# A change to a kernel

A Trainium2 kernel in raw Bass. Each change is traced through the code before it is run; then its result is given, and at the end why.

## The inputs

From the reference program:

~~~python
D_MODEL = 1024
BATCH = 1
SEQ = 256
DEPTH = 2
PLE_DIM = 256
MLA_HEADS = 8
MLA_NOPE = 64
MLA_ROPE = 32
MLA_V = 64
MLA_QK = MLA_NOPE + MLA_ROPE
MLA_Q_LORA = 384
MLA_KV_LORA = 128
ROPE_THETA = 10000.0
Q_BLOCK = 128
FNET_GROUPS = 4
GQA_Q_HEADS = 8
GQA_KV_HEADS = 2
GQA_GROUP = GQA_Q_HEADS // GQA_KV_HEADS
GQA_HEAD_DIM = 64
WINDOW = 128
WIN_BLOCK = 128
FFN_DIM = -(-8 * D_MODEL // (3 * 256)) * 256
RMS_EPS = 1e-6
IN_SPLITS = (MLA_Q_LORA, MLA_KV_LORA, MLA_ROPE,
             GQA_Q_HEADS * GQA_HEAD_DIM, GQA_KV_HEADS * GQA_HEAD_DIM, GQA_KV_HEADS * GQA_HEAD_DIM,
             D_MODEL, D_MODEL, D_MODEL)
IN_COLS = sum(IN_SPLITS)
N_HEADS = 16
HEAD_DIM = 64
ATTN_DIM = N_HEADS * HEAD_DIM
ROT_DIM = HEAD_DIM // 4
ROPE_THETA_2 = 500000.0
D_FF = 2816
FFN_RESIDUAL_WEIGHT = 0.5
N_A_LAYERS = DEPTH // 2
N_B_LAYERS = DEPTH - N_A_LAYERS
DILATION_PAIRS = ((128, 1), (512, 4), (2048, 16))
MOBA_BLOCK = 256
MOBA_TOPK = 3
MOBA_Q_CHUNK = 32
def setup_inputs(seed=0):
    out = dict(first_inputs(seed))
    for name, value in second_inputs(seed + 1).items():
        if name != "x":
            out[name + "_2"] = value
    return out
def setup_inputs(seed=0):
    import zlib
    import numpy as np
    out = dict(_drawn_inputs(seed))
    spreads = {}
    factors = {'mla_q_norm': 3.635,
     'gqa_sink': 5.743,
     'ffn1_norm_2': 8.0,
     'mix_norm_2': 8.0,
     'ffn2_norm_2': 8.0,
     'kv_norm_2': 8.0,
     'final_norm_2': 2.727}
    for name, (base, spread) in spreads.items():
        noise = np.random.default_rng([zlib.crc32(name.encode()), seed]).standard_normal(out[name].shape)
        drawn = base * np.exp(spread * noise) if base else spread * noise
        out[name] = __import__('jax').numpy.asarray(drawn.astype(out[name].dtype))
    for name, factor in factors.items():
        out[name] = (out[name] * factor).astype(out[name].dtype)
    return out
~~~

## The kernel

This version passes the check below. Parts that the changes do not touch are left out, as marked.

~~~python
import math
from contextlib import ExitStack
import numpy as np
import concourse.bass as bass
from concourse import mybir
P = 128
S = 256
T = S // P
D = 1024
DT = D // P
DEPTH = 2
PLE = 256
EPS = 1e-6
# ... lines 14 to 28 left out
CH = 256
# ... lines 30 to 46 left out
U_OUT, U_PROJ, U_FFN, U_PGATE, UNITS1 = 30, 34, 35, 68, 72
# ... lines 48 to 53 left out
HF_Z, HF_UQ, HF_UKV, HF_F, HF_GB, HF_BB, HF_GA, HF_BA, HF_GC, HF_BC, HF_OUT, HF_PROJ, HF_DOWN, HF_PG = (
    0, 6, 10, 12, 24, 28, 32, 34, 36, 38, 40, 42, 44, 46)
HALF2 = runs(("v", 2), ("a", 8), ("v", 2), ("v", 2), ("a", 2), ("v", 2), ("a", 6), ("v", 2), ("v", 2))
TURN1 = runs(("v", 4), ("v", 2), ("a", 2), ("v", 2), ("a", 4), ("v", 4), ("a", 16), ("v", 2),
             ("v", 4), ("v", 4), ("v", 2 * NCH), ("v", 4))
TN_MIX, TN_C, TN_QC, TN_KC, TN_Q, TN_K, TN_HEAD, TN_P, TN_MERGE, TN_FFN, TN_HID, TN_PLE = (
# ... lines 60 to 65 left out
CLASSES = {
    "half": (HALF1, HALF2),
    "turn": (TURN1, TURN2),
# ... lines 69 to 73 left out
WARM_SHORT, WARM_LONG = 8, 12
AHEAD_ONE, AHEAD_TWO = 6, 3
BASE = 1
BY_DMA = ("landed", "gain_in", "aux_in")
PER_LAYER = dict(
    landed=32 * UNITS1 // SLOTS, hi=UNITS1, lo=UNITS1,
    half_done=len(HALF1), turn_done=len(TURN1), score_done=2 * H1, gu_done=2 * NCH, pair_done=H1,
    half_hi=3 * FGROUPS, turn_hi=TURN1.count("v") - 6, pair_hi=H1,
# ... lines 82 to 88 stand in the diff
        PER_LAYER[f"{_c}_read_{_e}"] = _one.count(_e)
PER_CHUNK = dict(landed=32, hi=3, lo=3, used=2, gu_done=2, gu_read_v=2, turn_done=2, turn_hi=2,
                 turn_read_v=2, silu=2)
def unit_ends():
# ... lines 93 to 100 left out
    def ffn(gu, hf):
        out = [*plain(1), ("gu_done", gu + 2)]
        for c in range(1, NCH):
            out += [*plain(1), ("gu_done", gu + 2 * c + 2), *plain(1)]
        return [*out, ("half_done", hf + 2)]
    one = []
# ... lines 107 to 112 left out
    for units, hf in ((4, HF_GA), (2, HF_BA), (4, HF_GC), (2, HF_BC),
                      (4, HF_OUT), (1, HF_PROJ)):
        one += wide(units, hf)
    one += ffn(0, HF_DOWN) + wide(4, HF_PG)
    assert len(one) == UNITS1
# ... lines 118 to 120 left out
    two = ffn(0, 0) + wide(4, 2) + wide(4, 4) + values(6) + wide(4, 10)
    two += ffn(2 * NCH, 12) + wide(4, 14) + ffn(4 * NCH, 16)
    two += wide(4, 18) + values(20) + wide(4, 24) + ffn(6 * NCH, 26)
    return one, two, per_layer
ENDS1, ENDS2, PER_LAYER["used"] = unit_ends()
class Place:
# ... lines 127 to 129 left out
    def at(self, name, n):
        key = {"landed": "landed", "gain_in": "gain_in"}.get(name.rstrip("0123456789"), name)
        per = PER_LAYER[key]
        if self.layer is None:
# ... lines 134 to 136 left out
        else:
            assert DEPTH == 2
            v = self.layer * (per + n)
        if self.chunk is not None:
            v = v + self.chunk * PER_CHUNK[key]
        return v if key in BY_DMA else v + BASE
    def read(self, cls, k):
        one, two = CLASSES[cls]
        if self.layer is None and k >= 0:
# ... lines 146 to 150 left out
    def end_of(self, u):
        if self.layer is None and u >= 0:
# ... lines 153 to 156 left out
        return name, n - PER_LAYER[name]
def two_blocks(nc, A, out):
    ctx = ExitStack()
    with ctx:
# ... lines 161 to 174 left out
        hid_hi = sb("hid_hi", [P, CH // P, S], F32R)
        hid_lo = sb("hid_lo", [P, CH // P, S], F32R)
# ... lines 177 to 182 left out
        stat = sb("stat", [P, 16, 2])
        soft = sb("soft", [P, 5, 4, 2])
        sink = sb("sink", [P, H1])
        half_pow = sb("half_pow", [P, 1])
        eps = sb("eps", [P, 1])
# ... lines 188 to 219 left out
        with block2:
# ... lines 221 to 223 left out
            k2 = b2("k2", [P, T, D])
# ... lines 225 to 227 left out
            o2_hi = b2("o2_hi", [P, DT, S], F32R)
            o2_lo = b2("o2_lo", [P, DT, S], F32R)
# ... lines 230 to 242 left out
        counted = [sem(name) for name in PER_LAYER if name not in BY_DMA]
# ... lines 244 to 261 left out
        def _(sp):
            w = Place()
            def load(u, parts):
                sp.wait_ge(sem("lo"), w.at("lo", u - SLOTS + 1))
                assert len(parts) == 2
# ... lines 267 to 307 left out
            with sp.Fori(0, DEPTH) as li:
# ... lines 309 to 337 left out
                wide(U_PROJ, "w_ple_proj", li, 0)
                ffn_units(U_FFN, ("w_ffn_gate", "w_ffn_up", "w_ffn_down"), li)
# ... lines 340 to 361 left out
            def shared(k0, kts, n0, cols):
                return A["kv_w_2"][k0 * P:(k0 + kts) * P, n0:n0 + cols].rearrange("(k p) n -> p k n", p=P)
            for j in range(4):
                v = u_view(raw, u + j, 2, D)
                load(u + j, [(v[:, k:k + 1, :], shared(2 * j + k, 1, 0, D)) for k in range(2)])
# ... lines 367 to 371 left out
            for i in range(4):
                v = u_view(raw, u + 4 + i, 4, D // 2)
                load(u + 4 + i, [(v[:, k:k + 2, :], shared(4 * (i % 2) + k, 2, D + i // 2 * (D // 2), D // 2))
# ... lines 375 to 384 left out
        def _(pe):
# ... lines 386 to 392 left out
            def unit_there(u):
                pe.wait_ge(sem("lo"), w.at("lo", u + 1))
            def product(outs, hi, lo, whs, wls, start, stop):
                for o, a in zip(outs, whs):
                    nc.tensor.matmul(o, hi, a, start=start, stop=False)
                for o, a in zip(outs, wls):
                    nc.tensor.matmul(o, hi, a, start=False, stop=False)
                for o, a in zip(outs, whs):
                    last = nc.tensor.matmul(o, lo, a, start=False, stop=stop)
                return last
            def turn(k, src, n, rows=P, dst=None):
# ... lines 404 to 408 left out
            def stay_warm(k, n):
                free_before("turn", k)
                for _ in range(n):
                    nc.tensor.transpose(ps[:, 2 + k % 2, 0:P], ident[:, :], ident[:, :])
            def rows(k, name, n, src=None, ahead=AHEAD_TWO):
                src = ht if src is None else src
                turned = [False, False]
                def turn_tile(t):
                    if not turned[t]:
                        turned[t] = True
                        pe.wait_ge(sem(name), w.at(name, n + t + 1))
                        for g in range(2):
                            turn(k + 2 * t + g, lambda j: src[:, t, (4 * g + j) * P:(4 * g + j + 1) * P], 4)
                def ready(t, kt):
                    if kt in (0, ahead):
                        turn_tile(0 if (t, kt) == (0, 0) else 1)
                    if kt % 4 == 0:
                        was_read("turn", k + 2 * t + kt // 4)
                return ready, turn_tile
            def wide_job(u, units, hf, hi, lo, ready=None, late=None):
                for j0 in range(0, units, 2):
                    for t in range(T):
                        for j in range(j0, min(j0 + 2, units)):
                            if t == 0:
                                unit_there(u + j)
                            if j == 0:
                                free_before("half", hf + t)
                            if late and (j, t) == (units - 1, T - 1):
                                late()
                            vh, vl = u_view(whi, u + j, 2, D), u_view(wlo, u + j, 2, D)
                            for k in range(2):
                                kt = 2 * j + k
                                if ready is not None:
                                    ready(t, kt)
                                outs = [ps[:, 4 + 2 * t + n, :] for n in range(2)]
                                last = product(outs, hi[:, kt, t * P:(t + 1) * P], lo[:, kt, t * P:(t + 1) * P],
                                               [vh[:, k, n * 512:(n + 1) * 512] for n in range(2)],
                                               [vl[:, k, n * 512:(n + 1) * 512] for n in range(2)],
                                               j == 0 and k == 0, j == units - 1 and k == 1)
                            if j == units - 1:
                                last.then_inc(sem("half_done"), 1)
                            elif t == T - 1:
                                last.then_inc(sem("used"), 1)
            def ffn(u, gu, tn, hf, ready, between=None):
                def gate_up(u, gu, ready=None):
                    def tile(t, units=range(2)):
                        if 0 in units:
                            free_before("gu", gu + t)
                        for j in units:
# ... lines 458 to 460 left out
                            for k in range(4):
                                kt = 4 * j + k
                                if ready is not None:
# ... lines 464 to 476 left out
                def down(u, tn, tiles=range(T), start=False, stop=False, between=None):
                    unit_there(u)
                    hi, lo = (tail[:, 0], tail[:, 1]) if stop else (hid_hi, hid_lo)
                    vh, vl = u_view(whi, u, 2, D), u_view(wlo, u, 2, D)
                    for t in tiles:
# ... lines 482 to 484 left out
                        for k in range(2):
                            if k == 1 and between is not None:
                                between()
                            outs = [ps[:, 4 + 2 * t + n, :] for n in range(2)]
                            last = product(outs, hi[:, k, t * P:(t + 1) * P], lo[:, k, t * P:(t + 1) * P],
# ... lines 490 to 521 left out
                down(u + 3, tn, tiles=(1,), stop=True, between=between)
            def head(i, sc, tn, q, k, v, causal):
                rows = q[0].shape[0]
# ... lines 525 to 581 left out
            def attend_beside(heads, others):
                n = len(heads)
                assert len(others) == n
# ... lines 585 to 596 left out
            def layer1():
                ready, turn_first = rows(TN_MIX, "h_ready", 0, ahead=AHEAD_ONE)
                turn_first(0)
# ... lines 600 to 698 left out
                def half_job(i, hi, lo, tiles=range(T)):
# ... lines 700 to 702 left out
                    for t in tiles:
# ... lines 704 to 706 left out
                        for k in range(4):
                            last = product([ps[:, 4 + 2 * t, :]], hi[:, 4 * j + k, t * P:(t + 1) * P],
                                           lo[:, 4 * j + k, t * P:(t + 1) * P],
# ... lines 710 to 730 left out
                wide_job(U_GATE_A, 4, HF_GA, act_hi, act_lo, after_heads)
                wide_job(U_BR_A, 2, HF_BA, co_hi, co_lo)
                wide_job(U_GATE_C, 4, HF_GC, act_hi, act_lo)
                pe.wait_ge(sem("aux_in"), w.at("aux_in", 32))
                for t in range(T):
                    turn(TN_P + t, lambda j: probT[:, 0, t, j * P:(j + 1) * P], PLE // P)
                merged, turn_merged = rows(TN_MERGE, "h_ready", 2)
                wide_job(U_BR_C, 2, HF_BC, oc_hi, oc_lo, late=lambda: turn_merged(0))
# ... lines 739 to 747 stand in the diff
                pe.sem_inc(s, BASE)
            pe.wait_ge(s_ident, 2)
            with pe.Fori(0, DEPTH) as li:
# ... lines 751 to 754 left out
            def h_rows(ahead=AHEAD_TWO):
                nonlocal tn, hr
                hr += 2
                tn += 4
                return rows(tn - 4, "h_ready", hr - 2, ahead=ahead)
            def ffn_here(ready):
                nonlocal u, gu, tn, hf
                u0, gu0, tn0, hf0 = u, gu, tn, hf
                u, gu, tn, hf = u + UNITS_FFN, gu + 2 * NCH, tn + 2 * NCH, hf + 2
                if tn == len(TURN2):
                    ffn(u0, gu0, tn0, hf0, ready)
                    return None
# ... lines 767 to 775 stand in the diff
                base = tn
                tn += 4
                def turn_heads(e):
# ... lines 779 to 783 left out
            def beside(steps, ready=None):
                def call(t, kt):
                    if ready is not None:
# ... lines 787 to 799 left out
            def value_block(c, j, t, hi, lo, steps=None):
# ... lines 801 to 806 left out
                for k in range(4):
# ... lines 808 to 810 left out
                    last = product([ps[:, 4 + 2 * t, :]], hi[:, kt, t * P:(t + 1) * P], lo[:, kt, t * P:(t + 1) * P],
# ... lines 812 to 816 left out
            def output_block(p, pair, tiles=range(T)):
# ... lines 818 to 823 left out
                for t in tiles:
                    if p == 0:
                        free_before("half", hf + t)
                    last = product([ps[:, 4 + 2 * t + n, :] for n in range(2)],
                                   o2_hi[:, p, t * P:(t + 1) * P], o2_lo[:, p, t * P:(t + 1) * P],
# ... lines 829 to 834 left out
            def mix(heads, pair, hi, lo, steps):
                nonlocal u, hf
                ready, turn_rows = h_rows(AHEAD_ONE)
                for j in range(2):
                    for t in range(T):
                        value_block(0, j, t, hi, lo, steps)
                values, uv, uo, ho = hf, u, u + 4, hf + 2 * T
                def value_late(j, t):
                    nonlocal u, hf
                    u, hf = uv, values
                    value_block(1, j, t, hi, lo)
# ... lines 846 to 863 left out
            ready = ffn_here(h_rows(AHEAD_ONE)[0])
            wide_here(act_hi, act_lo, ready)
            turn_q, last_q = head_turner("q_ready", 1, q2)
            wide_here(act_hi, act_lo, beside({(0, 4 + e): lambda e=e: turn_q(e) for e in range(4)}))
            turn_k, last_k = head_turner("k_ready", 1, k2)
# ... lines 869 to 873 left out
            def beside_values(turner):
                steps = {(0, 0, 1 + e): lambda e=e: turner(e) for e in range(2)}
                steps.update({(1, 0, 2 + e): lambda e=e: turner(2 + e) for e in range(2)})
                steps.update({(1, 1, 1): first_score, (1, 1, 3): heads[1][0]})
# ... lines 878 to 885 stand in the diff
            heads = heads_here(H2)
            ready = mix(heads, H2 // 2, o2_hi, o2_lo, beside_values(turn_q))
            ffn_here(ready)
        def stat_of(w, n):
            return n % PER_LAYER["squared"] if w.layer is not None else n
        def scale_of(w, n):
            c = stat_of(w, n)
            return stat[:, c, 1:2]
# ... lines 894 to 896 left out
        def _(act):
            w = Place()
            done = [0]
            def split(n):
                for _ in range(n):
                    u = done[0]
                    if w.layer is None and u == len(ENDS2):
                        return
                    act.wait_ge(landed[u % SLOTS], w.at(f"landed{u % SLOTS}", 32 * (u // SLOTS + 1)))
                    if not at_start:
                        name, k = w.end_of(u - SLOTS)
                        act.wait_ge(sem(name), w.at(name, k))
                    words = unit_words(u) if w.layer is not None else UW
                    nc.scalar.activation(whi[:, u % SLOTS, 0:words], raw[:, u % SLOTS, 0:words], ACT.Copy)\
                        .then_inc(sem("hi"), 1)
                    done[0] += 1
# ... lines 913 to 916 left out
            def turned_copy(k, dst, n=4, rows=P):
                act.wait_ge(sem("turn_done"), w.at("turn_done", k + 1))
                nc.scalar.activation(dst, ps[0:rows, 2 + k % 2, 0:n * P].rearrange("p (j c) -> p j c", j=n),
                                     ACT.Copy).then_inc(sem("turn_read_a"), 1)
            def turned_rows_hi(k, tiles=range(T), dst=act_hi):
                for t in tiles:
                    for g in range(2):
                        turned_hi(k + 2 * t + g, dst[:, 4 * g:4 * g + 4, t * P:(t + 1) * P])
# ... lines 925 to 928 left out
            def square(n, src):
                words = src.shape[-1]
                act.wait_ge(sem("squared"), w.at("squared", n))
                nc.scalar.activation(junk[:, 0:words], src, ACT.Square, scale=float(words) ** -0.5,
                                     accum_out=stat[:, stat_of(w, n), 0:1])\
# ... lines 934 to 936 left out
            def ffn(gu, tn, norm):
                def silu(gu, t, tn=None):
                    act.wait_ge(sem("gu_done"), w.at("gu_done", gu + t + 1))
                    if tn is not None:
                        act.wait_ge(sem("turn_done"), w.at("turn_done", tn + t + 1))
                    nc.scalar.activation(hid[:, t, :], ps[:, t, 0:CH], ACT.Silu, scale=scale_of(w, norm + t))\
                        .then_inc(sem("silu"), 1)
                def hidden_hi(tn, tiles=range(T), dst=hid_hi):
                    for t in tiles:
                        turned_hi(tn + t, dst[:, :, t * P:(t + 1) * P], CH // P)
                def chunk(gu, tn):
                    silu(gu, 0, tn)
                    hidden_hi(tn)
                    split(1)
                    silu(gu, 1, tn)
                    split(2)
                inverse_there(norm)
                silu(gu, 0)
                split(1)
                inverse_there(norm + 1)
                silu(gu, 1)
                split(1)
                chunk(gu + 2, tn)
                with act.Fori(0, NCH - 3) as i:
                    w.chunk = i
                    chunk(gu + 4, tn + 2)
                w.chunk = None
                done[0] += 3 * (NCH - 4)
                last = NCH - 1
                gu, tn = gu + 2 * last, tn + 2 * last
                hidden_hi(tn - T)
                silu(gu, 0, tn - T)
                split(1)
                hidden_hi(tn, (0,), tail[:, 0])
                silu(gu, 1, tn - T)
                split(1)
                hidden_hi(tn, (1,), tail[:, 0])
            def exps(i, scale=None, sink_h=None, causal=False):
# ... lines 975 to 980 left out
                if sink_h is not None:
                    nc.scalar.activation(es, nm, ACT.Exp, bias=sink[:, sink_h:sink_h + 1])
                for t in range(T):
                    cols = (t + 1) * P if causal else S
                    src = prob[:, i % PROBS, t, 0:cols] if scale is None else ps[:, i % 2, t * S:t * S + cols]
# ... lines 986 to 988 left out
                last.then_inc(sem("expd" if scale is None else "score_read_a"), 1)
# ... lines 990 to 998 left out
            def pair_hi(pair, dst):
                act.wait_ge(sem("pair_done"), w.at("pair_done", pair + 1))
                src = ps[:, 3 if w.layer is None else 5 + 2 * (pair % 2), 0:S]
                nc.scalar.activation(dst, src, ACT.Copy).then_inc(sem("pair_hi"), 1)
            def layer1():
                turned_rows_hi(TN_MIX, (1,))
# ... lines 1005 to 1092 left out
                for t in range(T):
                    turned_hi(TN_P + t, hid_hi[:, :, t * P:(t + 1) * P], PLE // P)
                split(1)
                turned_rows_hi(TN_MERGE, (0,))
                split(1)
                turned_rows_hi(TN_MERGE, (1,))
                split(2)
                def copy_proj(t):
                    half_there(HF_PROJ + t)
                    nc.scalar.activation(gate[:, t, :], half_bank(HF_PROJ + t, 2), ACT.Copy)\
# ... lines 1103 to 1106 left out
                def square_x(n, t, ready):
                    act.wait_ge(sem("x_ready"), w.at("x_ready", ready))
                    square(n, xs[:, t, :])
# ... lines 1110 to 1119 stand in the diff
                square_x(9, 1, 2)
                ffn(0, TN_HID, 8)
                square_half(10, HF_DOWN)
                split(1)
                square_half(11, HF_DOWN + 1)
                turned_rows_hi(TN_PLE, (0,))
                split(1)
                turned_rows_hi(TN_PLE, (1,))
# ... lines 1128 to 1133 left out
                    act.wait_ge(sem("e_ready"), w.at("e_ready", t + 1))
                    square(n, ht[:, t, :])
                gate_e(0)
# ... lines 1137 to 1144 stand in the diff
            act.dma_start(posk[:, :], A["positions"][0:1, :].partition_broadcast(P).rearrange("p a n -> p (a n)")).then_inc(s_in["pos"], 16)
            for t in range(T):
                act.dma_start(posq[:, t:t + 1], A["positions"][0, t * P:(t + 1) * P].rearrange("(p a) -> p a", a=1))\
# ... lines 1148 to 1156 left out
            turned_rows_hi(TN_MIX, (0,))
# ... lines 1158 to 1161 left out
            with act.Fori(0, DEPTH) as li:
# ... lines 1163 to 1165 left out
                assert done[0] == UNITS1 + SLOTS, done
            w.layer = None
            done[0] = SLOTS
            sq, tn, hf, gu, hv = T, 0, 0, 0, 0
            def square_tile(ready, t):
                act.wait_ge(sem("half_read_v"), w.at("half_read_v", ready + t + 1))
# ... lines 1172 to 1179 stand in the diff
                square_tile(hv - T, 1)
                sq, tn = sq + T, tn + 4
                if again:
                    for t in range(T):
                        square_tile(hv - T, t)
                    sq += T
            def ffn_here():
# ... lines 1187 to 1193 stand in the diff
                    early()
                split(1)
                for t in range(T):
                    half_there(hf + t)
# ... lines 1198 to 1205 stand in the diff
                nc.scalar.activation(v2[:, t, c * 512:(c + 1) * 512], half_bank(hf + 2 * c + t), ACT.Identity,
                                     scale=scale_of(w, norm + t)).then_inc(sem("half_read_a"), 1)
            def turn_queries(between=0):
                nonlocal tn
                for t in range(T):
                    for g in range(2):
                        turned_copy(tn + 2 * t + g, qT2[:, 4 * g:4 * g + 4, t * P:(t + 1) * P])
                    if t == 0:
                        split(between)
                tn += 4
            def attend(sc, norm):
                nonlocal tn, hf
                copy_values(0, 0, norm)
                exps(sc, causal=True)
                copy_values(0, 1, norm)
                for s in range(1, H2 + 2):
# ... lines 1222 to 1225 left out
                    if s >= 2 and s % 2:
                        pair = (s - 2) // 2
                        pair_hi((sc // 2) + pair, o2_hi[:, pair, :])
                    if 1 <= s <= H2:
                        probs_turned(sc + s - 1, tn + s - 1, True)
                    if s in (3, 4):
                        copy_values(1, s - 3, norm)
                tn += H2
                hf += 2 * T
            turned_rows_hi(tn, (1,))
            tn += 4
            ffn_here()
            next_rows()
            copy_out(q2, sq - T)
            copy_out(k2, sq - T, early=turn_queries)
            tn += 4
            split(1)
            attend(0, sq - T)
            hf, hv = hf + T, hv + T
            next_rows()
# ... lines 1246 to 1253 stand in the diff
            ffn_here()
            next_rows()
            tn += 4
            copy_out(q2, sq - T)
            turn_queries(between=1)
            attend(H2, shared)
            hf, hv = hf + T, hv + T
            next_rows()
            ffn_here()
# ... lines 1263 to 1265 left out
        def _(dve):
            w = Place()
            done = [0]
            links = [0]
            def link(ins):
                ins.then_inc(sem("v_link"), 1)
                links[0] += 1
                dve.wait_ge(sem("v_link"), w.at("v_link", links[0]))
            def split(n):
                for _ in range(n):
                    u = done[0]
                    if w.layer is None and u == len(ENDS2):
                        return
                    dve.wait_ge(sem("hi"), w.at("hi", u + 1))
                    words = unit_words(u) if w.layer is not None else UW
                    nc.vector.tensor_tensor(wlo[:, u % SLOTS, 0:words], raw[:, u % SLOTS, 0:words],
                                            whi[:, u % SLOTS, 0:words].bitcast(F32), ALU.subtract)\
                        .then_inc(sem("lo"), 1)
                    done[0] += 1
            def rest(dst, src, hi):
                return nc.vector.tensor_tensor(dst, src, hi.bitcast(F32), ALU.subtract)
            hi_n = [0]
            def turned_lo(k, dst, hi, n=4):
                hi_n[0] += 1
                dve.wait_ge(sem("turn_hi"), w.at("turn_hi", hi_n[0]))
                rest(dst, ps[:, 2 + k % 2, 0:n * P].rearrange("p (j c) -> p j c", j=n), hi)\
                    .then_inc(sem("turn_read_v"), 1)
            def turned_copy(k, dst, n=4, rows=P):
                dve.wait_ge(sem("turn_done"), w.at("turn_done", k + 1))
                nc.vector.tensor_copy(dst, ps[0:rows, 2 + k % 2, 0:n * P].rearrange("p (j c) -> p j c", j=n))\
                    .then_inc(sem("turn_read_v"), 1)
            def turned_rows_lo(k, t=None, lo=act_lo, hi=act_hi):
                for tt in range(T) if t is None else (t,):
                    for g in range(2):
                        at = (slice(None), slice(4 * g, 4 * g + 4), slice(tt * P, (tt + 1) * P))
                        turned_lo(k + 2 * tt + g, lo[at], hi[at])
# ... lines 1302 to 1305 left out
            def scaled(n, g, dst, src, cols=None):
                dve.wait_ge(sem("inverse"), w.at("inverse", n + 1))
                dve.wait_ge(sem(f"gain_in{g % 2}"), w.at(f"gain_in{g % 2}", 16 * (g // 2 + 1)))
                row = gains[:, g % 2, :] if cols is None else gains[:, g % 2, cols[0]:cols[1]]
                return nc.vector.scalar_tensor_tensor(dst, src, stat[:, stat_of(w, n), 1:2], row,
# ... lines 1311 to 1316 left out
            def ffn(gu, tn, norm, first=None, then=None):
                def times_up(gu, t):
                    dve.wait_ge(sem("silu"), w.at("silu", gu + t + 1))
                    nc.vector.scalar_tensor_tensor(hid[:, t, :], ps[:, t, CH:2 * CH], scale_of(w, norm + t),
                                                   hid[:, t, :], ALU.mult, ALU.mult).then_inc(sem("gu_read_v"), 1)
                def hidden_lo(tn, tiles=range(T), lo=hid_lo, hi=hid_hi):
                    for t in tiles:
                        at = (slice(None), slice(None), slice(t * P, (t + 1) * P))
                        turned_lo(tn + t, lo[at], hi[at], CH // P)
                def chunk(gu, tn):
                    times_up(gu, 0)
                    hidden_lo(tn)
                    split(1)
                    times_up(gu, 1)
                    split(2)
                inverse_there(norm)
                times_up(gu, 0)
                split(1)
                inverse_there(norm + 1)
                times_up(gu, 1)
                split(1)
                chunk(gu + 2, tn)
                with dve.Fori(0, NCH - 3) as i:
                    w.chunk = i
                    chunk(gu + 4, tn + 2)
                w.chunk = None
                done[0] += 3 * (NCH - 4)
                hi_n[0] += T * (NCH - 4)
                gu, tn = gu + 2 * (NCH - 1), tn + 2 * (NCH - 1)
                hidden_lo(tn - T)
                times_up(gu, 0)
                split(1)
                hidden_lo(tn, (0,), tail[:, 1], tail[:, 0])
# ... lines 1350 to 1360 stand in the diff
                if add is None:
                    link(nc.vector.tensor_reduce(mx, ps[:, i % 2, :].rearrange("p (t n) -> p t n", t=T),
                                                 AX.X, ALU.max))
# ... lines 1364 to 1367 left out
                nc.vector.memset(nm if sink_h is not None else mx, 0.0)
                if sink_h is None:
                    for t in range(T):
                        cols = (t + 1) * P if causal else S
                        last = nc.vector.tensor_tensor_reduce(
                            out=prob[:, i % PROBS, t, 0:cols], in0=ps[:, i % 2, t * S:t * S + cols],
                            in1=add[:, t, 0:cols], scale=-scale, scalar=3e38, op0=ALU.add, op1=ALU.min,
# ... lines 1375 to 1377 left out
                for t in range(T):
                    cols = (t + 1) * P if causal else S
                    last = nc.vector.tensor_tensor_reduce(
                        out=prob[:, i % PROBS, t, 0:cols], in0=ps[:, i % 2, t * S:t * S + cols],
                        in1=add[:, t, 0:cols], scale=scale, scalar=-3e38, op0=ALU.add, op1=ALU.max,
# ... lines 1383 to 1388 left out
            def normalise(i, ready, with_sink=False, causal=False):
                _, _, sm, rs, es = soft_of(i)
                dve.wait_ge(sem(ready[0]), w.at(*ready))
                if with_sink:
                    link(nc.vector.tensor_tensor(sm, sm, es, ALU.add))
                link(nc.vector.reciprocal(rs, sm))
# ... lines 1395 to 1399 left out
            def pair_lo(pair, dst, hi):
                dve.wait_ge(sem("pair_hi"), w.at("pair_hi", pair + 1))
                src = ps[:, 3 if w.layer is None else 5 + 2 * (pair % 2), 0:S]
                rest(dst, src, hi).then_inc(sem("pair_read_v"), 1)
            def residual(n, g, hf, t):
# ... lines 1405 to 1407 left out
                nc.vector.tensor_tensor(xs[:, t, :], xs[:, t, :], ht[:, t, :], ALU.add)\
                    .then_inc(sem("x_ready"), 1)
            def norm_x(g, t, ready):
                dve.wait_ge(sem("x_ready"), w.at("x_ready", ready))
                gained(g, ht[:, t, :], xs[:, t, :]).then_inc(sem("h_ready"), 1)
            def layer1():
                nonlocal half_hi
                half_hi = 0
                turned_rows_lo(TN_MIX, 1)
# ... lines 1417 to 1466 left out
                def head_shifts(i):
                    if i < H1:
                        shifts(i, scale=float(QK) ** -0.5)
                    elif i < heads:
# ... lines 1471 to 1473 left out
                        shifts(i, add=alibi[:, i % 2], scale=float(G_HD) ** -0.5, sink_h=i - H1)
                    if i < heads:
                        normalise(i, ("score_read_a", i + 1) if i < H1 else ("expd", i - H1 + 1), i >= H1)
                def other(x):
# ... lines 1478 to 1489 left out
                    if x == 0:
                        done[0] += 2
                        dve.wait_ge(sem("lo"), w.at("lo", done[0]))
# ... lines 1493 to 1501 left out
                for s in range(heads + 1):
                    head_shifts(s + 1)
                    if s >= 1 and s % 2 == 0:
                        pair = (s - 1) // 2
                        k = pair % (H1 // 2)
                        hi, lo = (co_hi, co_lo) if pair < H1 // 2 else (oc_hi, oc_lo)
                        pair_lo(pair, lo[:, k, :], hi[:, k, :])
# ... lines 1509 to 1511 left out
                def add_branch(t, gate_hf, hf, ready):
# ... lines 1513 to 1516 left out
                    nc.vector.tensor_tensor(ht[:, t, :], ht[:, t, :], gate[:, t, :], ALU.add)\
# ... lines 1518 to 1523 left out
                for t in range(T):
                    at = (slice(None), slice(None), slice(t * P, (t + 1) * P))
                    turned_lo(TN_P + t, hid_lo[at], hid_hi[at], PLE // P)
                add_branch(0, HF_GC, HF_BC, "h_ready")
                turned_rows_lo(TN_MERGE, 0)
                split(1)
                add_branch(1, HF_GC + 1, HF_BC + 1, "h_ready")
# ... lines 1531 to 1543 stand in the diff
                turned_rows_lo(TN_PLE, 0)
                split(1)
                residual(11, 4, HF_DOWN + 1, 1)
                split(1)
                turned_rows_lo(TN_PLE, 1)
# ... lines 1549 to 1554 left out
                def add_embedded(n, t):
                    link(scaled(n, 5, ht[:, t, :], ht[:, t, :]))
                    nc.vector.tensor_tensor(xs[:, t, :], xs[:, t, :], ht[:, t, :], ALU.add)\
                        .then_inc(sem("x_ready"), 1)
                embed(0)
# ... lines 1560 to 1567 stand in the diff
                norm_x(6, 1, 6)
                split(1)
            def turn_of(i):
                return TN_HEAD + i if w.layer is not None else head_turns[i]
# ... lines 1572 to 1574 left out
            for t in range(T):
                gained(0, ht[:, t, :], xs[:, t, :]).then_inc(sem("h_ready"), 1)
            split(1)
            turned_rows_lo(TN_MIX, 0)
# ... lines 1579 to 1590 left out
            assert n_parts[0] == PART_STEPS
# ... lines 1592 to 1596 left out
            parts(nc.vector.tensor_tensor(df[:, 0, :], df[:, 0, :], mask[:, 0, :], ALU.add))
# ... lines 1598 to 1600 left out
            assert n_parts[0] == DISTANCE_STEPS
            with dve.Fori(0, DEPTH) as li:
                w.layer = li
                done[0], links[0], hi_n[0] = SLOTS, 0, T
                layer1()
                assert done[0] == UNITS1 + SLOTS, done
                assert links[0] == PER_LAYER["v_link"], links
                assert hi_n[0] == PER_LAYER["turn_hi"] + T, hi_n
            w.layer = None
            done[0], links[0], hi_n[0] = SLOTS, 0, T
            n, tn, hf, gu = T, 0, 0, 0
            head_turns = {}
            def norm_tile(t, added=None):
                if added is not None:
                    _, name, k = w.read("half", added)
                    dve.wait_ge(sem(name), w.at(name, k))
                gained(n // 2, ht[:, t, :], xs[:, t, :]).then_inc(sem("h_ready"), 1)
            def add_tile(t, scale):
                half_there(hf + t)
                if scale is None:
                    nc.vector.tensor_tensor(xs[:, t, :], xs[:, t, :], half_bank(hf + t, 2), ALU.add)\
                        .then_inc(sem("half_read_v"), 1)
                else:
                    nc.vector.scalar_tensor_tensor(xs[:, t, :], half_bank(hf + t, 2), scale, xs[:, t, :],
                                                   ALU.mult, ALU.add).then_inc(sem("half_read_v"), 1)
            def add_and_norm(scale=None, lo=act_lo, hi=act_hi):
                nonlocal n, tn, hf
                if scale is None:
                    add_tile(0, scale)
                    norm_tile(0, hf)
# ... lines 1631 to 1638 stand in the diff
                n, tn, hf = n + T, tn + 4, hf + T
            def ffn_here():
                nonlocal tn, gu
                def first_norm():
                    if n // 2 < 7:
                        norm_tile(0, hf)
                ffn(gu, tn, n - T, lambda: add_tile(0, 0.5), first_norm)
                tn, gu = tn + 2 * NCH, gu + 2 * NCH
            def turn_keys(between=0):
                nonlocal tn
                for t in range(T):
                    for g in range(2):
                        turned_copy(tn + 2 * t + g, kT2[:, 4 * g:4 * g + 4, t * P:(t + 1) * P])
                    if t == 0:
                        split(between)
                tn += 4
            def attend(sc, mask_n):
# ... lines 1656 to 1659 left out
                for s in range(H2 + 3):
                    if s < H2:
                        shifts(sc + s, add=mask, scale=float(HD2) ** -0.5, causal=True)
                    if s >= 4 and s % 2 == 0:
                        pair = (s - 3) // 2
                        pair_lo(sc // 2 + pair, o2_lo[:, pair, :], o2_hi[:, pair, :])
# ... lines 1666 to 1670 left out
            turned_rows_lo(tn, 1)
            tn += 4
            ffn_here()
# ... lines 1674 to 1677 left out
            turn_keys(between=1)
            attend(0, 1)
            add_and_norm()
            ffn_here()
            add_and_norm(0.5, o2_lo, o2_hi)
# ... lines 1683 to 1686 left out
            turned_rows_lo(tn, 0)
            split(1)
            turned_rows_lo(tn, 1)
            n, tn = n + T, tn + 4
            ffn_here()
# ... lines 1692 to 1699 left out
            ffn_here()
# ... lines 1701 to 1705 left out
        def _(pool):
            w = Place()
            links = [0]
            def link(ins):
                ins.then_inc(sem("g_link"), 1)
                links[0] += 1
                pool.wait_ge(sem("g_link"), w.at("g_link", links[0]))
# ... lines 1713 to 1720 stand in the diff
                    pool.wait_ge(sem(after[0]), w.at(*after))
                pool.dma_start(gains[:, slot, :], A["gains"][bass.ds(row, 1), :].partition_broadcast(P)
                               .rearrange("p a n -> p (a n)")).then_inc(sem(f"gain_in{slot}"), 16)
            def rotate(src, dst, c, s, n_heads, half, ready):
# ... lines 1725 to 1734 left out
                link(last)
# ... lines 1736 to 1738 left out
                for t in range(tiles):
                    nc.gpsimd.tensor_tensor(dst[0][:, t], a[:, t], b[:, t], ALU.subtract)
                    last = nc.gpsimd.tensor_tensor(dst[1][:, t], c_[:, t], d[:, t], ALU.add)
                last.then_inc(sem(ready), 1)
            def layer1(li):
# ... lines 1744 to 1749 left out
                load_gain(li * 6 + 2, 0, ("h_ready", 2))
# ... lines 1751 to 1766 left out
                for i in range(H1):
# ... lines 1768 to 1772 left out
                    if i == 1:
                        for u in (U_GATE_B, U_GATE_B + 1):
                            pool.wait_ge(sem("lo"), w.at("lo", u))
                            pool.wait_ge(sem("hi"), w.at("hi", u + 1))
                            nc.gpsimd.tensor_tensor(wlo[:, u % SLOTS, :], raw[:, u % SLOTS, :],
                                                    whi[:, u % SLOTS, :].bitcast(F32), ALU.subtract)\
                                .then_inc(sem("lo"), 1)
# ... lines 1780 to 1785 left out
                load_gain(li * 6 + 5, 1, ("h_ready", 6))
# ... lines 1787 to 1797 left out
            nc.gpsimd.memset(half_pow[:, :], -0.5)
            nc.gpsimd.memset(eps[:, :], EPS)
# ... lines 1800 to 1828 left out
            for which in range(2):
                quarter = 0.25 if which == 0 else 0.0
                table(nc.gpsimd.tensor_scalar(turns_, angle, 1.0 / two_pi, quarter, ALU.mult, ALU.add))
                table(nc.gpsimd.tensor_scalar(turns_, turns_, magic, None, ALU.add))
                table(nc.gpsimd.tensor_scalar(turns_, turns_, magic, None, ALU.subtract))
                src = angle
                for part in (part1, part2, part3):
                    table(nc.gpsimd.tensor_scalar(whole, turns_, -part, None, ALU.mult))
                    table(nc.gpsimd.tensor_tensor(near, whole, src, ALU.add))
                    src = near
                table(nc.gpsimd.tensor_scalar(near, near, quarter * two_pi, 3.141592, ALU.add, ALU.min))
                table(nc.gpsimd.tensor_scalar(cs1[:, which], near, -3.141592, None, ALU.max))
            assert n_table[0] == ANGLE_STEPS
# ... lines 1842 to 1845 left out
            table(nc.gpsimd.tensor_tensor(df[:, 1, :], df[:, 1, :], mask[:, 1, :], ALU.add))
# ... lines 1847 to 1849 left out
            assert n_table[0] == SETUP_STEPS
            pool.wait_ge(s_parts, DISTANCE_STEPS)
            setup(nc.gpsimd.affine_select(out=mask[:, 0, :], in_=mask[:, 0, :], compare_op=ALU.is_ge, fill=BIG,
                                          base=P, pattern=[[-1, S]], channel_multiplier=1))
            setup(nc.gpsimd.affine_select(out=mask[:, 1, :], in_=mask[:, 1, :], compare_op=ALU.is_ge, fill=BIG,
                                          base=0, pattern=[[1, S]], channel_multiplier=-1))
# ... lines 1856 to 1866 stand in the diff
                nonlocal n
                for t in range(T):
                    inverse(n + t)
                n += T
                if n // 2 + 1 < 8:
                    load_gain(first_row + n // 2 + 1, (n // 2 + 1) % 2, ("h_ready", n))
            def rotate_heads(buf, ready, after, n_ready):
                v = buf[:, :, :].rearrange("p t (h c) -> p t h c", h=H2)
                for t in range(T):
                    one = slice(t, t + 1)
                    pool.wait_ge(sem("half_read_a"), w.at("half_read_a", after - T + t + 1))
# ... lines 1878 to 1886 left out
            load_gain(first_row + 2, 0, ("h_ready", 2))
            norm_here()
            rotate_heads(q2, "q_ready", 2, 1)
            rotate_heads(k2, "k_ready", 4, 1)
# ... lines 1891 to 1894 left out
            rotate_heads(k2, "k_ready", 10, 2)
# ... lines 1896 to 1923 left out
def device_arrays(inputs):
    arrays = {n: np.ascontiguousarray(inputs[n]) for n in ("x", "p", "positions", "gqa_sink", *_WEIGHTS)}
    rows = []
    for i in range(DEPTH):
# ... lines 1928 to 1930 left out
        rows += [inputs["norm_mix_pre"][i], latent, inputs["norm_mix_post"][i], inputs["norm_ffn_pre"][i],
                 inputs["norm_ffn_post"][i], inputs["norm_ple"][i]]
    for i in range(DEPTH):
        rows += [inputs["ffn1_norm_2"][i], inputs["mix_norm_2"][i], inputs["ffn2_norm_2"][i]]
        if i == 0:
            rows.append(inputs["kv_norm_2"])
    rows.append(inputs["final_norm_2"])
    arrays["gains"] = np.stack([np.asarray(r, np.float32) for r in rows])
# ... lines 1939 to 1951 left out
~~~

## The check

Each version is built for the chip and then run in the instruction-level simulator with its race detector on. The run must end, and the outputs must be finite and agree with the reference within bounds. A version can fail by a data race, a semaphore race, a deadlock, NaN or inf, wrong values, a read of memory that it has not written, or a refusal by the build. The simulator fills memory that was never written with NaN and refuses most reads of bytes that still belong to an earlier tile. The race detector takes semaphore waits and drains, with what follows from them, as order. Queue order serves between TensorE's matmuls and transposes, except in the row-tile case below; on another engine it does not order a compute instruction's write after an earlier compute instruction's read, whatever the distance. It also counts as data races, when nothing orders them, two engines on one PSUM bank and 32-partition quadrant, reads included; two matmuls from different row tiles of one tiling mode into one bank and quadrant; and two Pool instructions in which different Q7 cores both read or both write the same 16 partitions, the cores being counted from each operand's start partition. A wait on an engine's compute instruction covers its earlier compute instructions. Most reads of SBUF or PSUM bytes last written under another tensor's name are refused, padding included.

## Change 1, to the kernel above

~~~diff
--- before.py
+++ after.py
@@ -82,7 +82,7 @@
     squared=14, inverse=14, gain_in=48, aux_in=32, silu=2 * NCH,
     h_ready=6, c_ready=2, x_ready=6, e_ready=2, merged=2,
     q_ready=1, k_ready=1, kc_ready=1, shift=2 * H1, expd=H1, probs=2 * H1, alibi=H1,
-    v_link=34, g_link=16,
+    v_link=34, g_link=2,
 )
 for _c, (_one, _) in CLASSES.items():
     for _e in SPIN:
@@ -739,9 +739,9 @@
                 wide_job(U_OUT, 4, HF_OUT, act_hi, act_lo, merged)
                 for t in range(T):
                     was_read("turn", TN_P + t)
-                wide_job(U_PROJ, 1, HF_PROJ, hid_hi, hid_lo)
-                ffn(U_FFN, 0, TN_HID, HF_DOWN, rows(TN_FFN, "h_ready", 4, ahead=AHEAD_ONE)[0])
-                stay_warm(TN_PLE, WARM_SHORT)
+                ready, turn_first = rows(TN_FFN, "h_ready", 4, ahead=AHEAD_ONE)
+                wide_job(U_PROJ, 1, HF_PROJ, hid_hi, hid_lo, late=lambda: turn_first(0))
+                ffn(U_FFN, 0, TN_HID, HF_DOWN, ready)
                 wide_job(U_PGATE, 4, HF_PG, act_hi, act_lo, rows(TN_PLE, "x_ready", 2, xs)[0])
                 stay_warm(len(TURN1) + TN_MIX, WARM_LONG)
             for s in counted:
@@ -767,9 +767,9 @@
                 after, turn_after = h_rows()
                 ffn(u0, gu0, tn0, hf0, ready, lambda: turn_after(0))
                 return after
-            def wide_here(hi, lo, ready=None):
+            def wide_here(hi, lo, ready=None, late=None):
                 nonlocal u, hf
-                wide_job(u, 4, hf, hi, lo, ready)
+                wide_job(u, 4, hf, hi, lo, ready, late)
                 u, hf = u + 4, hf + 2
             def head_turner(name, n, src):
                 nonlocal tn
@@ -878,8 +878,9 @@
                 return steps
             ready = mix(heads, 0, act_hi, act_lo, beside_values(turn_k))
             ready = ffn_here(ready)
-            wide_here(o2_hi, o2_lo, ready)
-            ready = ffn_here(h_rows(AHEAD_ONE)[0])
+            after, turn_after = h_rows(AHEAD_ONE)
+            wide_here(o2_hi, o2_lo, ready, lambda: turn_after(0))
+            ready = ffn_here(after)
             turn_k, last_k = head_turner("k_ready", 2, k2)
             wide_here(act_hi, act_lo, beside({(1, 4 + e): lambda e=e: turn_k(e) for e in range(4)}, ready))
             turn_q, last_q = head_turner("q_ready", 2, q2)
@@ -1110,10 +1111,10 @@
                 square_half(6, HF_OUT)
                 split(1)
                 square_half(7, HF_OUT + 1)
+                turned_rows_hi(TN_FFN, (0,))
                 copy_proj(0)
                 split(1)
                 square_x(8, 0, 1)
-                turned_rows_hi(TN_FFN, (0,))
                 copy_proj(1)
                 split(1)
                 turned_rows_hi(TN_FFN, (1,))
@@ -1137,8 +1138,8 @@
                 square_e(12, 0)
                 split(1)
                 gate_e(1)
+                turned_rows_hi(len(TURN1) + TN_MIX, (0,))
                 square_e(13, 1)
-                turned_rows_hi(len(TURN1) + TN_MIX, (0,))
                 square_x(14, 0, 5)
                 square_x(15, 1, 6)
                 split(1)
@@ -1172,8 +1173,8 @@
                 square(sq + t, xs[:, t, :])
             def next_rows(again=False, dst=act_hi):
                 nonlocal sq, tn
+                split(1)
                 turned_rows_hi(tn, (0,), dst)
-                split(1)
                 square_tile(hv - T, 0)
                 split(1)
                 turned_rows_hi(tn, (1,), dst)
@@ -1187,7 +1188,7 @@
                 nonlocal tn, hf, gu, hv
                 ffn(gu, tn, sq - T)
                 tn, hf, gu, hv = tn + 2 * NCH, hf + T, gu + 2 * NCH, hv + T
-            def copy_out(dst, norm, early=None, late=False):
+            def copy_out(dst, norm, early=None, between=None):
                 nonlocal hf
                 split(1)
                 if early is not None:
@@ -1198,8 +1199,10 @@
                     inverse_there(norm + t)
                     nc.scalar.activation(dst[:, t, :], half_bank(hf + t, 2), ACT.Identity, scale=scale_of(w, norm + t))\
                         .then_inc(sem("half_read_a"), 1)
-                    if t == 0 or not late:
+                    if t == 0 or between is None:
                         split(1)
+                    if t == 0 and between is not None:
+                        between()
                 hf += T
             def copy_values(c, t, norm):
                 half_there(hf + 2 * c + t)
@@ -1246,8 +1249,7 @@
             ffn_here()
             next_rows(again=True, dst=o2_hi)
             shared = sq - 2 * T
-            copy_out(k2, shared, late=True)
-            turned_rows_hi(tn, (0,))
+            copy_out(k2, shared, between=lambda: turned_rows_hi(tn, (0,)))
             split(1)
             turned_rows_hi(tn, (1,))
             tn += 4
@@ -1350,11 +1352,11 @@
                 times_up(gu, 1)
                 if first is not None:
                     first()
+                if then is None:
+                    split(1)
                 hidden_lo(tn, (1,), tail[:, 1], tail[:, 0])
                 if then is not None:
                     then()
-                else:
-                    split(1)
             def shifts(i, add=None, scale=1.0, sink_h=None, causal=False):
                 mx, nm, _, _, _ = soft_of(i)
                 dve.wait_ge(sem("score_done"), w.at("score_done", i + 1))
@@ -1531,13 +1533,12 @@
                 turned_rows_lo(TN_MERGE, 1)
                 split(3)
                 residual(6, 2, HF_OUT, 0)
+                norm_x(3, 0, 1)
                 split(1)
                 residual(7, 2, HF_OUT + 1, 1)
-                norm_x(3, 0, 1)
                 turned_rows_lo(TN_FFN, 0)
-                split(1)
                 norm_x(3, 1, 2)
-                split(1)
+                split(2)
                 turned_rows_lo(TN_FFN, 1)
                 ffn(0, TN_HID, 8)
                 residual(10, 4, HF_DOWN, 0)
@@ -1560,8 +1561,8 @@
                 add_embedded(12, 0)
                 norm_x(6, 0, 5)
                 embed(1)
+                turned_rows_lo(len(TURN1) + TN_MIX, 0)
                 link(scaled(13, 5, ht[:, 1, :], ht[:, 1, :]))
-                turned_rows_lo(len(TURN1) + TN_MIX, 0)
                 nc.vector.tensor_tensor(xs[:, 1, :], xs[:, 1, :], ht[:, 1, :], ALU.add)\
                     .then_inc(sem("x_ready"), 1)
                 split(1)
@@ -1631,8 +1632,8 @@
                 else:
                     split(1)
                 turned_rows_lo(tn, 0, lo, hi)
+                split(1)
                 add_tile(1, scale)
-                split(1)
                 norm_tile(1, hf + 1)
                 split(1)
                 turned_rows_lo(tn, 1, lo, hi)
@@ -1713,8 +1714,7 @@
             def inverse(n):
                 pool.wait_ge(sem("squared"), w.at("squared", n + 1))
                 c = stat_of(w, n)
-                link(nc.gpsimd.tensor_tensor(stat[:, c, 1:2], stat[:, c, 0:1], eps[:, :], ALU.add))
-                nc.gpsimd.tensor_tensor(stat[:, c, 1:2], stat[:, c, 1:2], half_pow[:, :], ALU.pow)\
+                nc.gpsimd.tensor_scalar(stat[:, c, 1:2], stat[:, c, 0:1], EPS, -0.5, ALU.add, ALU.pow)\
                     .then_inc(sem("inverse"), 1)
             def load_gain(row, slot, after=None):
                 if after is not None:
@@ -1856,11 +1856,11 @@
             pool.wait_ge(s_trig, 1)
             with pool.Fori(0, DEPTH) as li:
                 w.layer = li
-                links[0] = T
+                links[0] = 0
                 layer1(li)
-                assert links[0] == PER_LAYER["g_link"] + T, links
+                assert links[0] == PER_LAYER["g_link"], links
             w.layer = None
-            links[0] = T
+            links[0] = 0
             n = T
             first_row = 6 * DEPTH
             def norm_here():
~~~

### Trace

1. Hunks in order.
 - `g_link` per layer 16 → 2.
 - PE layer 1: `turn_first(0)` for TN_FFN moves into `wide_job(U_PROJ, 1, ...)` as `late`; `stay_warm(TN_PLE, ...)` goes (banks 2/3).
 - `wide_here` takes `late`; the shared-key job uses it for `turn_after(0)`.
 - ACT layer 1: `turned_rows_hi(TN_FFN, (0,))` ahead of `copy_proj(0)`; next-MIX tile 0 ahead of `square_e(13, 1)`.
 - ACT `next_rows`: `split(1)` ahead of the tile 0 copy. `copy_out`: `late` becomes `between`, so the tile 0 copy runs ahead of the t=1 output copy.
 - DVE: `split(1)` ahead of the last `hidden_lo` when `then` is None; `norm_x(3, 0, 1)` ahead of `residual(7)`; splits regrouped; next-MIX `turned_rows_lo` ahead of `scaled(13)`; `split(1)` ahead of `add_tile(1)`.
 - Pool: two instructions and a link become one `tensor_scalar` on `stat`; `links[0]` starts at 0.

2. `g_link` count. The old layer had 14 inverses (`inverse=14`), each with one link, and 16 in all, so rotation accounts for 2. The new value 2 fits the assertion `links[0] == PER_LAYER["g_link"]`. The old start value T came from the two inverses before the loop, which no longer link, so 0 is right. In the second block the base is DEPTH·2 plus 0, and Pool has posted exactly 4. The counts agree.

3. New instruction: `nc.gpsimd.tensor_scalar(stat[:, c, 1:2], stat[:, c, 0:1], EPS, -0.5, ALU.add, ALU.pow)`. SBUF in and out, fp32, [128, 1], so no PSUM operand on Pool. The same file uses Pool `tensor_scalar` with two immediates and two ops, and Pool already computes `ALU.pow` in the tensor form. The Trainium skill does not say whether this exact pair is accepted; a residual risk stays. The value (ms+EPS)^-0.5 is unchanged. Column 0 comes from ACT, covered by the `squared` wait. No intermediate is stored, so the old RAW link has nothing left to guard.

4. Did the removed link order anything else? A wait on Pool's own semaphore also covered earlier Pool reads, such as the rotate scratch `a, b, c_, d`. In block 2, `rotate_heads(q2...)` and `rotate_heads(k2...)` run back to back with no inverse between, so rotate cannot lean on inverse links there; each rotate has its own `link(last)`. In layer 1 the lines between the two rotates are left out, so an incidental ordering there cannot be excluded or shown.

5. PE projection job. units=1, so `late` fires at (0, 1): t=0 is complete and `free_before("half", HF_PROJ+1)` has passed. `turn_first(0)` waits `h_ready` 5. DVE: `residual(6)`, `norm_x(3,0,1)` posts h_ready 5, `split(1)`, `residual(7)`. The free wait on HF_OUT+1 needs `residual(7)`, which needs inverse 7, from ACT `square_half(7)`, which precedes the moved `turned_rows_hi`. The DVE split between needs only the ACT split that follows `square_half(6)`. No cycle.
 ACT then waits for turns TN_FFN and +1, issued by PE after proj t=0; then `copy_proj(0)` reads a finished bank, and PE's t=1 needs nothing from ACT. Does the copy overwrite `act_hi` under a reader? The last reader is the U_OUT job, ahead of the turn on PE, and the `turn_done` wait covers it. The projection reads `hid_hi`, another buffer.
 Later `ready(0, 0)` finds `turned[0]` true and only does `was_read`; kt=1 turns tile 1 if AHEAD_ONE were 1, but AHEAD_ONE is 6, so it is at kt=6, waiting for h_ready 6 from `norm_x(3, 1, 2)`, whose way is free of PE's later work.

6. Gains at `norm_x(3, 0)`: gain 3 is slot 1, residual gain 2 is slot 0. Does a load into slot 0 keyed on h_ready 5 now overtake `residual(7)`? That load's line is left out. The printed loads wait for the last reader (`("h_ready", 6)` for row 5 after both `norm_x(3, ...)`); the last reader of row 2 posts `x_ready` 2. No printed line shows a fault. `ht` tile 0 is rewritten after the `x_ready` 1 wait, which covers the residual's read of it; `residual(7)` uses tile 1.

7. Split counts there. DVE old 1+1+1, new 1+2; ACT three both ways. DVE's second and third now both follow `norm_x(3,1)`. ACT's third follows `copy_proj(1)`, which needs proj t=1, reachable by step 5. In `ffn` with `then` None, DVE's final split needs ACT's final split, which ACT issues before `hidden_hi(tn, (1,), ...)`. Order fits.

8. Removed `stay_warm(TN_PLE)`: its `free_before("turn", TN_PLE)` is the wait the next real turn needs itself, and its transposes had no counted increment in `stay_warm`. No reader of their output exists. Closed.

9. Layer end. DVE: `norm_x(6, 0, 5)`, `embed(1)`, then `turned_rows_lo(len(TURN1)+TN_MIX, 0)`, then `scaled(13)`. ACT: `gate_e(1)`, tile 0 copy, `square_e(13, 1)`. PE turns tile 0 on `h_ready` from `norm_x(6, 0)`, already posted, after its gate job, which needs none of the delayed instructions. In layer 1 this is `turn_first(0)`, first in the body; in block 2 it sits in the first gate unit, whose split is about SLOTS units back, while only two splits remain pending. `scaled(13)` then gets its inverse after `square_e(13, 1)`. No cycle; `hi_n` order is unchanged.

10. ACT `next_rows`. Could the earlier split wait on PE work that needs the copy? NCH=11, so `ffn` has 33 units and ACT makes 2+3+24+2=31 splits, waiting on units 0..30. The moved split waits for unit 31, a plain `used` end of the down product of chunk 9. Its operands were written in ACT's earlier `hidden_hi(tn - T)`. The tile 0 turn needs DVE and free banks, not this copy. After `attend` the split waits a non-final unit of the output job, and PE consumes the new rows only in the following ffn. DVE: 30 splits in ffn, the 31st in `else: split(1)`, tile 0, then the 32nd, which ACT produced before its tile 0 copy. Consistent.

11. Shared-key job. `h_rows(AHEAD_ONE)` now precedes `wide_here`, which does not touch `tn` or `hr`, so numbers stay. The current rows use ahead=3; both tiles are turned by kt=3 and the last `was_read` is at kt=4. `late` fires at j=3, t=1, after every current turn, so parity and order hold. It waits `h_ready` from DVE's second normalisation; its lines (1683 to 1686) are left out, and the old DVE order put it after the current rows' copies and before the tile 0 copy.
 ACT: t=0 output copy (half_done from j=3, t=0, before `late`), split, tile 0 copy, then t=1. PE after the two turns finishes t=1 unaided. The copy writes `act_hi`, while this job reads `o2_hi`; earlier `act_hi` readers precede the turn. Splits: old three then one, new three then one. Closed.

12. Weighing. Counts, split order and buffer lifetimes close in every moved section. What remains is the Pool `add`/`pow` pair and any unseen reliance on the removed links or on a gain load keyed to h_ready 5. The riskiest new access is the `act_hi` tile 0 write during the shared-key job; it is closed by `wide_here(o2_hi, o2_lo, ...)` reading other buffers and by the `turn_done` wait. The forecast is a pass.

Verdict before the run: it passes the check (chance of passing: 77 in 100).

### Result

The version was refused by the build.

~~~text
AssertionError: tensor_scalar on nc.gpsimd: op0=add and op1=pow must each be one of bypass, add, subtract, mult, max, min, is_equal, is_gt, is_ge, is_le, is_lt, the Pool engine's TENSOR_SCALAR op set (neuron-cc: NCC_IXCG966 "Instruction engine check failed (Pool)"; a bit-vector op pair is a Vector-engine-only form there, NCC_IBIR766). not_equal and the bit-vector ops run on nc.vector.tensor_scalar; divide, pow, mod and abs_max on neither engine's tensor_scalar
  line 1949, in kernel: two_blocks(nc, aps, out)
  line 1706, in two_blocks: @blk.gpsimd
  line 1811, in _: inverse(t)
  line 1717, in inverse: nc.gpsimd.tensor_scalar(stat[:, c, 1:2], stat[:, c, 0:1], EPS, -0.5, ALU.add, ALU.pow)\
~~~

## Trying a fix

The build refuses `nc.gpsimd.tensor_scalar` in `inverse`: `op1=pow` is outside Pool's listed `tensor_scalar` set, while `op0=add` is in it. The traceback reaches line 1717 from `inverse(t)` at line 1811. Steps 3 and 12 named the pair only as a risk. The change put it in place of two `tensor_tensor` calls, add then pow. Naming `nc.vector` instead would not help: the message denies `pow` to both engines' `tensor_scalar`. This repair returns `pow` to the `tensor_tensor` form that already built, and orders its read of column 1 after the add's write by the link, which returns. The counts follow: 14 inverses plus 2 other links per layer make 16, and the two inverses before the loop make the start T. No other printed `tensor_scalar` uses `pow`.

~~~diff
--- before.py
+++ after.py
@@ -83,5 +83,5 @@
     h_ready=6, c_ready=2, x_ready=6, e_ready=2, merged=2,
     q_ready=1, k_ready=1, kc_ready=1, shift=2 * H1, expd=H1, probs=2 * H1, alibi=H1,
-    v_link=34, g_link=2,
+    v_link=34, g_link=16,
 )
 for _c, (_one, _) in CLASSES.items():
@@ -1715,5 +1715,6 @@
                 pool.wait_ge(sem("squared"), w.at("squared", n + 1))
                 c = stat_of(w, n)
-                nc.gpsimd.tensor_scalar(stat[:, c, 1:2], stat[:, c, 0:1], EPS, -0.5, ALU.add, ALU.pow)\
+                link(nc.gpsimd.tensor_tensor(stat[:, c, 1:2], stat[:, c, 0:1], eps[:, :], ALU.add))
+                nc.gpsimd.tensor_tensor(stat[:, c, 1:2], stat[:, c, 1:2], half_pow[:, :], ALU.pow)\
                     .then_inc(sem("inverse"), 1)
             def load_gain(row, slot, after=None):
@@ -1857,9 +1858,9 @@
             with pool.Fori(0, DEPTH) as li:
                 w.layer = li
-                links[0] = 0
+                links[0] = T
                 layer1(li)
-                assert links[0] == PER_LAYER["g_link"], links
+                assert links[0] == PER_LAYER["g_link"] + T, links
             w.layer = None
-            links[0] = 0
+            links[0] = T
             n = T
             first_row = 6 * DEPTH
~~~

The refused form is gone, and `inverse` with its link counts is again what passed before the change. `eps` and `half_pow` are still allocated and set. The restored link also removes the doubt of step 4 about ordering lost with it. The reordered copies, splits and early turns stay and have not yet been run, so a wait cycle or an early gain load in a left-out line could still show. The traced sections close, which favours a pass. Chance of passing: 82 in 100.

The patched version passed the check.

The run confirms that the refusal is gone and that the kept reorderings pass together with the restored pair, though the patched version was not run on a chip. No run tested a reordering hunk alone. The patch cures the fault and gives up the whole fusion in `inverse`, one link per call included. By the printed op set, the add alone could have stayed a `tensor_scalar`; that was not tried.

## Why change 1 failed

The rule comes from the build's own message: the engine's accepted set is tested for each op of a two-op instruction, so one allowed op does not carry the other. Before the change the power was taken in a `tensor_tensor` with `half_pow`, a form that the build accepts. The wait inside `link` ordered its read of column 1 of `stat` after the write by the add.

The trace in hindsight. Step 3 failed. It quoted the right line and named the right doubt, whether the `add`/`pow` pair is accepted, then carried it only as a residual risk. Its support was two kinds of code that do not cover the case: Pool `tensor_scalar` calls, whose printed ops are `ALU.mult`, `ALU.add`, `ALU.subtract`, `ALU.min` and `ALU.max`, and `ALU.pow` in the `tensor_tensor` form. The kernel also fills whole tiles, `half_pow` with -0.5 and `eps` with EPS, and spends a link per inverse so as to reach `pow` through `tensor_tensor`; that longer form was a printed sign that the two-immediate form might be unavailable.

Step 12 then ranked the `act_hi` write as the riskiest access, though the new instruction stood first among the items it had itself left open. Step 2's link arithmetic held: it derives the same 2 other links per layer and the same two inverses before the loop that the restored counts rest on. The reordering hunks, traced in steps 5 to 11, are kept whole in the patched version, which passed.

To carry over. When a change fuses two Pool instructions into one `tensor_scalar`, check each op against the set that engine accepts for that instruction form; an op seen only in `tensor_tensor` does not show that `tensor_scalar` takes it.
